# A change to a kernel

A Trainium2 kernel in Tile for eight cores. Each change is traced through the code before it is run; then its result is given, and at the end why.

## The inputs

From the reference program:

~~~python
D_MODEL = 1024
BATCH = 1
SEQ = 2048
DEPTH = 1
CHUNK = 64
WINDOW = 128
WINDOW_CHUNKS = WINDOW // CHUNK
N_Q_HEADS = 8
N_KV_HEADS = 2
Q_PER_KV = N_Q_HEADS // N_KV_HEADS
HEAD_DIM = 64
ATTN_WIDTH = N_Q_HEADS * HEAD_DIM
KV_WIDTH = N_KV_HEADS * HEAD_DIM
SSM_WIDTH = D_MODEL // 2
SSM_GROUP = 16
SSM_GROUPS = SSM_WIDTH // SSM_GROUP
SSM_STATE = 64
DT_MIN = 1e-3
DT_MAX = 1e-1
N_BRANCHES = 2
IN_WIDTH = ATTN_WIDTH + 2 * KV_WIDTH + SSM_WIDTH + N_BRANCHES * D_MODEL
D_FF = 2816
CONV_WIDTH = 3
REL_BUCKETS = 32
REL_MAX_DIST = 128
RMS_EPS = 1e-6
NEG_INF = -1e30
kernel_name = "hybrid_swa_sink_s5_convffn_block"
~~~

## The kernel

This version passes the check below. Parts that the changes do not touch are left out, as marked.

~~~python
import math
import ml_dtypes
import numpy as np
import concourse.bass as bass
from concourse import mybir
from concourse import replica_groups as rgp
from concourse.libnrt import CoreAddress
ALL = ("core_a", "core_b", "hbm")
BF = mybir.dt.bfloat16
F32 = mybir.dt.float32
ALU = mybir.AluOpType
ACT = mybir.ActivationFunctionType
AX = mybir.AxisListType
ET = mybir.EngineType
D = 1024
KT = 8
TOK = 256
DFF = 2816
FT = 22
EPS = 1e-6
NEG = -1e30
T = 8
NCH = 256
GROUP = [list(range(8))]
# ... lines 25 to 45 left out
def _bc(ap, axis, n):
    a = ap.unsqueeze(axis)
    shape = list(a.shape)
    shape[axis] = n
    return a.broadcast_to(shape)
def kernel(tc, ins, outs):
    nc = tc.nc
    out = outs[0]
    A = {k: ins[k][tuple(slice(None) for _ in ins[k].shape)] for k in ins}
    dve, act, pool_e, pe = nc.vector, nc.scalar, nc.gpsimd, nc.tensor
# ... lines 56 to 67 left out
    ptab_t = nc.inline_tensor(ptab.astype(bfn), name="c_ptab")
    bias_dram = nc.dram_tensor("bias_scratch", [128, 8, 320], BF)
    from contextlib import ExitStack
    with ExitStack() as es:
        cp = es.enter_context(tc.sbuf_pool(name="cp", bufs=1))
        wp = es.enter_context(tc.sbuf_pool(name="wp", bufs=15))
        mixer = es.enter_context(ExitStack())
        mp = mixer.enter_context(tc.sbuf_pool(name="mp", bufs=1))
        cur = [mixer.enter_context(tc.sbuf_pool(name="mk", bufs=2))]
        ps = es.enter_context(tc.psum_pool(name="ps", bufs=8))
        es.enter_context(nc.allow_non_contiguous_dma("small parameter loads"))
        def sb(name, shape, dt=F32):
            return cp.tile(shape, dt, name=name)
        def mb(name, shape, dt=F32):
            return mp.tile(shape, dt, name=name)
        def pst(shape, dt=F32, name="pt"):
            return ps.tile(shape, dt, name=name, tag="ps")
# ... lines 85 to 91 stand in the diff
        cst_t = sb("cst_t", [128, 128 + NCH + 320], BF)
        ident = cst_t[:, 0:128]
        iota = cst_t[:, 128 : 128 + NCH]
        onehot = cst_t[0:32, 128 + NCH :]
        vec_n = mb("vec_n", [8, 128], BF)
        vec_m = mb("vec_m", [12, 128], BF)
        nc.sync.dma_start(out=x_sb[:, 0, :], in_=xv[:, 0, :])
        nc.scalar.dma_start(out=cst_t[:], in_=ctab_t[:, :])
        nc.sync.dma_start(out=x_sb[:, 1, :], in_=xv[:, 1, :])
# ... lines 101 to 108 stand in the diff
        dve.memset(ca[:], 0.0)
        lall = mb("lall", [128, 8, 64], BF)
# ... lines 111 to 119 stand in the diff
            nc.sync.dma_start(out=w[:].rearrange("p (k n) -> p k n", k=k), in_=view)
            return w[:].rearrange("p (k n) -> p k n", k=k)
        win_v = A["w_in"][0].rearrange("(k p) n -> p k n", p=128)
        def win_chunk(c):
            return wchunk(win_v[:, :, c * 256 : (c + 1) * 256])
# ... lines 125 to 146 stand in the diff
            for dup in range(2):
                nc.sync.dma_start(out=c2[:, j, dup, :], in_=v)
        dsk = mb("dsk", [64, 1], BF)
        nc.sync.dma_start(out=dsk[:], in_=A["ssm_d"].rearrange("o c -> c o"))
# ... lines 151 to 158 stand in the diff
        wab_v = A["w_attn_branch"][0].rearrange("(kv m d) n -> kv d m n", kv=2, d=64)
        w_ab = []
        for i in range(2):
# ... lines 162 to 164 left out
                nc.sync.dma_start(out=wv[64 * kv : 64 * kv + 64], in_=wab_v[kv][:, 2 * i : 2 * i + 2, :])
            w_ab.append(wv)
# ... lines 167 to 175 stand in the diff
            wv = wchunk(wup_v[:, :, c * 256 : (c + 1) * 256])
            wg = wchunk(wup_v[:, :, DFF + c * 256 : DFF + (c + 1) * 256])
            w_up.append((wv, wg))
        nfin = sb("nfin", [128, D], BF)
        nc.sync.dma_start(out=nfin[:], in_=A["norm_final"].unsqueeze(0).broadcast_to([128, D]))
        w_dn = rows_chunks("w_down", DFF)
        def rstd_of(ss, ss_b, name):
            r = sb(name, [128, 1])
            dve.tensor_scalar(r[:], ss, ss_b, D * EPS, ALU.add, ALU.add)
            pool_e.tensor_tensor(r[:], r[:], mhalf[:], ALU.pow)
            return r
        xps = [pst([128, 4, TOK], BF) for _ in range(2)]
        for t in range(2):
            for k in range(KT):
                pe.transpose(xps[k // 4][:, k % 4, t * 128 : (t + 1) * 128], x_sb[:, t, k * 128 : (k + 1) * 128], ident)
            if t == 0:
                vps = pst([128, 8], BF)
# ... lines 193 to 200 stand in the diff
        act.activation(jn0[:, 0:512], x_sb[:, 1, 0:512], ACT.Square, accum_out=ss[:, 2:3])
        dve.scalar_tensor_tensor(
# ... lines 203 to 233 stand in the diff
        act.activation(dt[:], ldt[:], ACT.Exp)
        xr = mb("xr", [128, 2])
# ... lines 236 to 240 left out
        dve.tensor_tensor(xr[:], lam_re[:], dt[:], ALU.mult)
        dve.scalar_tensor_tensor(phi[:], lam_im[:], 1.0 / (2.0 * math.pi), dt[:], ALU.mult, ALU.mult)
        kx = mb("kx", [128, 2, NP])
        kc = mb("kc", [128, 2, 2, NP])
        for a in range(2):
# ... lines 246 to 271 stand in the diff
        dve.tensor_scalar(rr[:], rot[:, 0], MAGIC, MAGIC, ALU.add, ALU.subtract)
# ... lines 273 to 280 stand in the diff
            ups = [pst([128, TOK]) for _ in range(2)]
            for k in range(KT):
                for j in range(2):
                    pe.matmul(ups[j][:], w_u[i][:, k, j * 128 : j * 128 + 128], hT[:, k, :], start=k == 0, stop=k == KT - 1)
            for j in range(2):
                m = 2 * i + j
                for hf in range(2):
# ... lines 288 to 306 stand in the diff
        shf = mb("shf", [128, 2])
        act.activation(shf[:], phi[:], ACT.Sin, scale=TWO_PI / 2)
        act.activation(ES, ES, ACT.Sin, scale=TWO_PI)
        act.activation(EC, EC, ACT.Sin, scale=-TWO_PI, bias=qpi[:])
        qT = mb("qT", [128, 2, 4, TOK], BF)
        w_qp = wk([128, 4096], BF, "a8", 1)[:].rearrange("p (k m kv d) -> p k m kv d", k=KT, m=4, kv=2)
# ... lines 313 to 318 left out
        def q_mm(m):
            p = pst([128, TOK])
            for j in range(2 * KT):
                k = j % KT
                src = (xh, xl)[j // KT]
                lw = w_qp[:, k, m].rearrange("p kv d -> p (kv d)")
                pe.matmul(p[:], lw, src[:, k, :], start=j == 0, stop=j == 2 * KT - 1)
            qf = wk([128, TOK], F32, "qf", 2)
            dve.scalar_tensor_tensor(qf[:], p[:], 0.125, rrow[:], ALU.mult, ALU.mult)
            act.activation(qT[:, 0, m, :], qf[:], ACT.Copy)
            pool_e.tensor_tensor(qT[:, 1, m, :], qf[:], qT[:, 0, m, :], ALU.subtract)
        kk = mb("kk", [128, 2, 64 + TOK], BF)
        k_mm(1)
        kf = wk([128, TOK], F32, "qf", 2)
# ... lines 333 to 338 stand in the diff
            st = dict(start=k == 0, stop=k == KT - 1)
            pe.matmul(p[0:64, 2, :], hT[:, k, 192:256], w_kv[:, k, 128:256], **st)
        for k in range(KT):
            st = dict(start=k == 0, stop=k == KT - 1)
            pe.matmul(p[:, 1, :], hT[:, k, 64:192], w_kv[:, k, 128:256], **st)
        for k in range(KT):
            st = dict(start=k == 0, stop=k == KT - 1)
            pe.matmul(p[64:128, 0, :], hT[:, k, 0:64], w_kv[:, k, 128:256], **st)
        act.activation(v_sb[0:64, 2, :], p[0:64, 2, :], ACT.Copy)
        act.activation(v_sb[:, 1, :], p[:, 1, :], ACT.Copy)
        act.activation(v_sb[64:128, 0, :], p[64:128, 0, :], ACT.Copy)
        k_send = mb("k_send", [128, 2, 64], BF)
# ... lines 351 to 365 stand in the diff
        dve.reciprocal(e1[:], e1[:])
        dve.scalar_tensor_tensor(em[:], th[:], 2.0, e1[:], ALU.mult, ALU.mult)
        dve.scalar_tensor_tensor(e1[:], mag[:, :, 1], 1.0, em[:], ALU.subtract, ALU.subtract)
        dve.scalar_tensor_tensor(e1[:], xr[:], 1.0, e1[:], ALU.is_gt, ALU.mult)
        dve.tensor_tensor(em[:], em[:], e1[:], ALU.add)
# ... lines 371 to 378 stand in the diff
        dve.tensor_tensor(nr[:], nr[:], t2[:], ALU.add)
        ni = pw[:, 1, :, 1]
        cf = mb("cf", [128, 2, 2])
        dve.tensor_tensor(cf[:, 0], nr[:], lr[:], ALU.mult)
        dve.tensor_tensor(t2[:], ni, li[:], ALU.mult)
        dve.tensor_tensor(cf[:, 1], ni, lr[:], ALU.mult)
        dve.tensor_tensor(t3[:], nr[:], li[:], ALU.mult)
        dve.tensor_tensor(cf[:, 0], cf[:, 0], t2[:], ALU.add)
# ... lines 387 to 403 stand in the diff
                q1 = wk(o, F32, tag + "1", 1)
                for a in range(2):
                    eng.tensor_tensor(q0[:, a], a0[a], b0[a], ALU.mult)
                    eng.tensor_tensor(q1[:, a], a1[a], b1[a], ALU.mult)
                for a in range(2):
                    for b in range(2):
                        P = slice(64 * b, 64 * b + 64)
                        dst = write(ri, a, b)
                        if ri == 0:
# ... lines 413 to 464 stand in the diff
                tp = pst([128, 4, 128], BF)
                for k in range(4):
                    pe.transpose(tp[:, k, :], gx[:, ri, a, 2 * k : 2 * k + 2, :].rearrange("p l c -> p (l c)"), ident)
                if ri == 0:
# ... lines 469 to 493 stand in the diff
        esk = mb("esk", [128, 2, 8])
        pbs = {}
        def att_logits(t):
            ls = wk([128, KT * TOK], F32, "xg", 1)[:, 0:1536].rearrange("p (h k) -> p h k", h=8)
            tq = slice(t * 128, (t + 1) * 128)
            tk = slice(t * 128, t * 128 + 192)
            for mh in range(2):
                lg = [pst([128, 2, 192]) for _ in range(2)]
                for mi in range(2):
                    m = 2 * mh + mi
                    for n, (qi, ki) in enumerate(((0, 0), (1, 0), (0, 1))):
                        for kv in range(2):
                            R = slice(64 * kv, 64 * kv + 64)
# ... lines 507 to 519 left out
            for h_ in range(8):
                act.activation(
                    pb[:, h_, :], ls[:, h_, :], ACT.Exp, bias=mx[:, t, h_ : h_ + 1],
                    accum_out=sm[:, t, h_ : h_ + 1],
# ... lines 524 to 526 left out
        def att_out(t):
# ... lines 528 to 543 left out
            for m in range(4):
                for kv in range(2):
# ... lines 546 to 548 left out
                    pe.matmul(oo, v_sb[:, t, C], pt1[:, h_, :], start=True, stop=False)
                    pe.matmul(oo, v_sb[0:64, t + 1, C], pt2[:, h_, :], start=False, stop=True)
            dve.tensor_copy(attnT[:, :, t * 128 : (t + 1) * 128], o[:])
        gates = wk([128, 4096], BF, "a8", 1)[:].rearrange("p (m t) -> p m t", m=16)
        def gate(m):
            p = pst([128, TOK])
            w = w_g[m // 2]
# ... lines 556 to 561 stand in the diff
        tmp2 = mb("rtmp2", [128, 2, NCH])
        gr = mb("gr", [128, 2, NCH])
        gi = mb("gi", [128, 2, NCH])
        dve.tensor_tensor(wr[:], Sr, EC, ALU.mult)
        dve.tensor_tensor(tmp[:], Si, ES, ALU.mult)
        dve.tensor_tensor(wi[:], Si, EC, ALU.mult)
# ... lines 568 to 575 stand in the diff
            dve.tensor_tensor_scan(gr[:, a, :], r8, wr[:, a, :], 0.0, ALU.mult, ALU.add)
            dve.tensor_tensor_scan(gi[:, a, :], r8, wi[:, a, :], 0.0, ALU.mult, ALU.add)
        pool_e.tensor_tensor(wr[:], gi[:], EC, ALU.mult)
        pool_e.tensor_tensor(wi[:], gr[:], ES, ALU.mult)
# ... lines 580 to 590 stand in the diff
        for a in range(2):
            for ri in range(2):
                pe.matmul(lp[:], gx[:, ri, a, 0, :], ca[:, ri, a, 0:T, :].rearrange("p l c -> p (l c)"), start=n == 0, stop=n == 3)
# ... lines 594 to 596 left out
        dve.scalar_tensor_tensor(lall[0:64, 1, :], ident[0:64, 0:64], dskf[:], lp[:, 0:64], ALU.mult, ALU.add)
        dve.scalar_tensor_tensor(lall[64:128, 0, :], ident[0:64, 0:64], dskf[:], lp[:, 0:64], ALU.mult, ALU.add)
# ... lines 599 to 605 stand in the diff
        y_recv = mb("y_recv", [128, 8, 32, 4], BF)
        ysv = y_send.rearrange("p r c t -> p (r c) t")
        for tau in range(4):
            p = pst([128, NCH])
# ... lines 610 to 624 left out
            act.activation(ysv[:, :, tau], p[:], ACT.Gelu_apprx_tanh)
        with tc.collective(replica_groups=GROUP, shared_outs=[y_recv[:]], sems=1) as cc:
            (s,) = cc.sems
            inc = cc.remote_dma_broadcast_einops(
                y_recv[:].rearrange("p r c t -> p r (c t)"),
                y_send.rearrange("p r c t -> p r (c t)"),
# ... lines 631 to 644 stand in the diff
            for k in range(4):
                pe.matmul(p[:], w_ab[k // 2][:, k % 2, m * 128 : (m + 1) * 128], attnT[:, k, :], start=k == 0, stop=k == 3)
            dve.scalar_tensor_tensor(m1[:, m, :], gates[:, m, :], 1.0, p[:], ALU.add, ALU.mult)
        y2 = mb("y2", [128, 4, TOK], BF)
# ... lines 649 to 665 left out
        mixT = wk([128, KT, TOK], BF, "a4", 1)
        for m in range(8):
            p = pst([128, TOK])
            for k in range(4):
                pe.matmul(p[:], w_sb[k // 2][:, k % 2, m * 128 : (m + 1) * 128], yb[:, k, :], start=k == 0, stop=k == 3)
            m2 = wk([128, TOK], BF, "m2", 2)
            dve.scalar_tensor_tensor(m2[:], gates[:, 8 + m, :], 1.0, p[:], ALU.add, ALU.mult)
            dve.tensor_tensor(mixT[:, m, :], m1[:, m, :], m2[:], ALU.add)
        x2 = sb("x2", [128, 2, D])
# ... lines 675 to 747 stand in the diff
        ov = out[0].rearrange("(r t p) d -> p t r d", t=2, p=128)
        for t in range(2):
            x3 = wk([128, D], F32, "x3", 1)
            for hf in range(2):
                p = pst([128, 512])
                for i in range(FT):
# ... lines 754 to 757 left out
                S = slice(hf * 512, (hf + 1) * 512)
                dve.tensor_tensor(x3[:, S], p[:], x2[:, t, S], ALU.add)
            ss = sb(f"ss3{t}", [128, 1])
            jn = wk([128, D], BF, f"junk{t}", 1)
# ... lines 762 to 767 left out
            with tc.collective(replica_groups=GROUP, shared_outs=[rec], sems=1, alternate_barrier_sems=True) as cc:
                (s,) = cc.sems
                for arm in tc.SwitchCoreId([mybir.EngineType.Pool], n=128):
# ... lines 771 to 773 left out
                    if rank == 0:
                        cc.wait_entry_barrier(synchronizes=[rec])
# ... lines 776 to 779 left out
                        cc.wait_inc(s, tot, acquire=[rec])
                    else:
                        sp = rgp.logical_to_physical_core_id(arm.logical, 0)
                        to = CoreAddress.from_physical(tp_)
                        cc.remote_dma(
                            rec[:, rank, :], o_sb[:], remote_sem=s, pid=to.pnc, routing_id=to.rid,
# ... lines 786 to 789 left out
~~~

## The check

Each version is built for the chip and then run in the instruction-level simulator with its race detector on. The run must end, and the outputs must be finite and agree with the reference within bounds. A version can fail by a data race, a semaphore race, a deadlock, NaN or inf, wrong values, a read of memory that it has not written, or a refusal by the build. The simulator fills memory that was never written with NaN and refuses most reads of bytes that still belong to an earlier tile. Tile gives a tile its slot at its first write; tiles of one tag take their slots in the order in which the code first writes them, while other ready work may be reordered; a deadlock over slots is found when the kernel is built. The race detector takes semaphore waits and drains, with what follows from them, as order. Queue order serves between TensorE's matmuls and transposes, except in the row-tile case below; on another engine it does not order a compute instruction's write after an earlier compute instruction's read, whatever the distance. It also counts as data races, when nothing orders them, two engines on one PSUM bank and 32-partition quadrant, reads included; two matmuls from different row tiles of one tiling mode into one bank and quadrant; and two Pool instructions in which different Q7 cores both read or both write the same 16 partitions, the cores being counted from each operand's start partition. A wait on an engine's compute instruction covers its earlier compute instructions. Most reads of SBUF or PSUM bytes last written under another tensor's name are refused, padding included.

## Change 1, to the kernel above

~~~diff
--- before.py
+++ after.py
@@ -85,7 +85,7 @@
         def wk(shape, dt=F32, tag="wk", bufs=2):
             return cur[0].tile(shape, dt, name=tag, tag=tag, bufs=bufs)
         man = es.enter_context(ExitStack())
-        man.enter_context(tc.manual_schedule(engines={ET.PE, ET.DVE, ET.Activation, ET.SP}))
+        man.enter_context(tc.manual_schedule(engines={ET.PE, ET.DVE, ET.Activation, ET.SP, ET.Pool}))
         NP = 9
         x_sb = sb("x_sb", [128, 2, D], BF)
         xv = A["x"][0].rearrange("(t p) d -> p t d", p=128)
@@ -101,8 +101,6 @@
         nc.scalar.dma_start(out=vec_n[:], in_=A["norm_mix"].rearrange("o (k p) -> (o k) p", p=128))
         ones = sb("ones", [128, 128])
         dve.memset(ones[:], 1.0)
-        warm = sb("warm", [128, 1])
-        act.activation(warm[:], ones[:, 0:1], ACT.Exp)
         gx = mb("gx", [128, 2, 2, T, 64], BF)
         dve.memset(gx[:], 0.0)
         ca = mb("ca", [128, 2, 2, NP, 64], BF)
@@ -111,9 +109,14 @@
         dve.memset(lall[0:64, 0, :], 0.0)
         hst = mb("hst", [128, 2, 2, NCH + 1], BF)
         dve.memset(hst[:, :, :, 0:1], 0.0)
+        bias = mb("bias", [128, 2, 8, 192], BF)
+        dve.memset(bias[:, 1], NEG)
+        ss = mb("ss", [128, 4])
+        dve.memset(ss[:], 0.0)
+        qpi = mb("qpi", [128, 1])
+        dve.memset(qpi[:], math.pi / 2)
         mhalf = sb("mhalf", [128, 1])
         pool_e.memset(mhalf[:], -0.5)
-        bias = mb("bias", [128, 2, 8, 192], BF)
         def wchunk(view):
             w = wp.tile([128, 2048], BF, name="w", tag="w")
             k = view.shape[1]
@@ -125,22 +128,29 @@
         lam_re = mb("lam_re", [128, 2], BF)
         lam_im = mb("lam_im", [128, 2], BF)
         ldt = mb("ldt", [128, 2], BF)
+        nc.scalar.dma_start(out=lam_re[:], in_=A["lam_re"][0].rearrange("(a b) p -> (b p) a", b=2))
+        warm = sb("warm", [128, 1])
+        act.activation(warm[:], ones[:, 0:1], ACT.Exp)
         ldv = A["log_dt"][0:1, :].rearrange("o (a b) -> o b a", b=2)
         for b in range(2):
             nc.gpsimd.dma_start(
                 out=ldt[64 * b : 64 * b + 64, :], in_=ldv[:, b, :].broadcast_to([64, 2])
             )
-        nc.gpsimd.dma_start(out=lam_re[:], in_=A["lam_re"][0].rearrange("(a b) p -> (b p) a", b=2))
         nc.gpsimd.dma_start(out=lam_im[:], in_=A["lam_im"][0].rearrange("(a b) p -> (b p) a", b=2))
+        relb = mb("relb", [32, 8], BF)
+        nc.gpsimd.dma_start(out=relb[:], in_=A["rel_bias"][:, :])
         br = mb("br", [128, 2, 16], BF)
         bi = mb("bi", [128, 2, 16], BF)
         w_kv = win_chunk(2)
         w_u = [win_chunk(3), win_chunk(4)]
         nc.sync.dma_start(out=br[:], in_=A["ssm_b_re"][0].rearrange("(a b) p c -> (b p) a c", b=2))
         nc.sync.dma_start(out=bi[:], in_=A["ssm_b_im"][0].rearrange("(a b) p c -> (b p) a c", b=2))
-        relb = mb("relb", [32, 8], BF)
-        nc.sync.dma_start(out=relb[:], in_=A["rel_bias"][:, :])
         w_q = [wchunk(win_v[:, 4 * i : 4 * i + 4, 0:512]) for i in range(2)]
+        nc.sync.dma_start(out=vec_m[0:8, :], in_=A["norm_ffn"].rearrange("o (k p) -> (o k) p", p=128))
+        nc.sync.dma_start(out=vec_m[8:12, :], in_=A["b_glu"].rearrange("o (k p) -> (o k) p", p=128))
+        cv_n = sb("cv_n", [44, 4, 128], BF)
+        nc.sync.dma_start(out=cv_n[:, 0:3, :], in_=A["conv_w"][0].rearrange("j (k p) -> k j p", p=128))
+        nc.sync.dma_start(out=cv_n[:, 3, :], in_=A["conv_b"].rearrange("o (k p) -> (o k) p", p=128))
         c2 = mb("c2", [64, 2, 2, 64], BF)
         for j, nm in enumerate(("ssm_c_re", "ssm_c_im")):
             v = A[nm][0].rearrange("g c p -> (g c) p")
@@ -151,8 +161,6 @@
         sink_b = mb("sink_b", [128, 8], BF)
         nc.sync.dma_start(out=sink_b[:], in_=A["attn_sinks"][0:1, :].broadcast_to([128, 8]))
         w_g = [win_chunk(5 + i) for i in range(8)]
-        nc.sync.dma_start(out=vec_m[0:8, :], in_=A["norm_ffn"].rearrange("o (k p) -> (o k) p", p=128))
-        nc.sync.dma_start(out=vec_m[8:12, :], in_=A["b_glu"].rearrange("o (k p) -> (o k) p", p=128))
         def rows_chunks(name, n_rows):
             v = A[name][0].rearrange("(k p) n -> p k n", p=128)
             return [wchunk(v[:, 2 * i : 2 * i + 2, :]) for i in range(n_rows // 256)]
@@ -167,9 +175,6 @@
         w_glu = wchunk(A["w_glu"][0].rearrange("(k p) n -> p k n", p=128))
         w_sb = rows_chunks("w_ssm_branch", 512)
         w_o = rows_chunks("w_out", 1024)
-        cv_n = sb("cv_n", [44, 4, 128], BF)
-        nc.sync.dma_start(out=cv_n[:, 0:3, :], in_=A["conv_w"][0].rearrange("j (k p) -> k j p", p=128))
-        nc.sync.dma_start(out=cv_n[:, 3, :], in_=A["conv_b"].rearrange("o (k p) -> (o k) p", p=128))
         wup_v = A["w_up"][0].rearrange("(k p) n -> p k n", p=128)
         w_up = []
         for c in range(11):
@@ -193,8 +198,6 @@
                 pe.transpose(vps[:], vec_n[0:8, :], ident[0:8, 0:8])
         gmix = sb("gmix", [128, 8])
         dve.tensor_copy(gmix[:], vps[:])
-        ss = mb("ss", [128, 4])
-        dve.memset(ss[:], 0.0)
         jn0 = wk([128, D], BF, "junk0", 1)
         jn1 = wk([128, D], BF, "junk1", 1)
         act.activation(jn0[:], x_sb[:, 0, :], ACT.Square, accum_out=ss[:, 0:1])
@@ -203,31 +206,6 @@
             jn1[:, 512:], x_sb[:, 1, 512:], 1.0, x_sb[:, 1, 512:], ALU.mult, ALU.mult, accum_out=ss[:, 3:4]
         )
         rs = [rstd_of(ss[:, 2 * t : 2 * t + 1], ss[:, 2 * t + 1 : 2 * t + 2], f"rs{t}") for t in range(2)]
-        xh = mb("xh", [128, KT, TOK], BF)
-        xl = wk([128, KT, TOK], BF, "a4", 1)
-        xg = wk([128, KT * TOK], F32, "xg", 1)[:].rearrange("p (k t) -> p k t", k=KT)
-        for k in range(4):
-            act.activation(xh[:, 4 + k, :], xps[1][:, k, :], ACT.Copy, scale=gmix[:, 4 + k : 5 + k])
-        dve.tensor_tensor(xh[:, 0:4, :], xps[0][:], _bc(gmix[:, 0:4], 2, TOK), ALU.mult)
-        for k in range(KT):
-            act.activation(xg[:, k, :], xps[k // 4][:, k % 4, :], ACT.Copy, scale=gmix[:, k : k + 1])
-            pool_e.tensor_tensor(xl[:, k, :], xg[:, k, :], xh[:, k, :], ALU.subtract)
-        rrow_p = pst([128, TOK])
-        dg = wk([128, TOK], F32, "qf", 2)[:].rearrange("p (t n) -> p t n", t=2)
-        for t in range(2):
-            dve.tensor_scalar(dg[:, t, :], ident, rs[t][:], 32.0, ALU.mult, ALU.mult)
-        rrow = mb("rrow", [128, TOK])
-        hT = mb("hT", [128, KT, TOK], BF)
-        k_ps = pst([128, TOK])
-        def k_mm(lo):
-            for k in range(KT):
-                pe.matmul(k_ps[:], w_kv[:, k, 0:128], (xh, xl)[lo][:, k, :], start=lo == 0 and k == 0, stop=lo == 1 and k == KT - 1)
-        k_mm(0)
-        for t in range(2):
-            pe.matmul(rrow_p[:, t * 128 : (t + 1) * 128], ones[:], dg[:, t, :], start=True, stop=True)
-        dve.tensor_copy(rrow[:], rrow_p[:])
-        for k in range(KT):
-            dve.scalar_tensor_tensor(hT[:, k, :], xps[k // 4][:, k % 4, :], gmix[:, k : k + 1], rrow[:], ALU.mult, ALU.mult)
         TWO_PI = 6.283185
         MAGIC = 12582912.0
         dt = mb("dt", [128, 2])
@@ -246,26 +224,55 @@
             dve.tensor_scalar(kx[:, a, :], iota[:, 0:NP], xr[:, a : a + 1], None, ALU.mult)
         dve.tensor_scalar(t2[:], phi[:], MAGIC, MAGIC, ALU.add, ALU.subtract)
         mag = mb("mag", [128, 2, NP])
-        act.activation(mag[:], kx[:], ACT.Exp)
         xm = mb("xm", [128, 2])
         dve.tensor_scalar(xm[:], xr[:], 1.0, None, ALU.min)
         dve.tensor_tensor(phi[:], phi[:], t2[:], ALU.subtract)
         th = mb("th", [128, 2])
-        act.activation(th[:], xm[:], ACT.Tanh, scale=0.5)
         dve.tensor_copy(lr[:], lam_re[:])
         dve.tensor_copy(li[:], lam_im[:])
         for a in range(2):
             dve.tensor_scalar(kc[:, 0, a, :], iota[:, 0:NP], phi[:, a : a + 1], None, ALU.mult)
         rk = mb("rk", [128, 2, NP])
         rot = mb("rot", [128, 2, 2, NCH])
-        rr = wk([128, 2, NCH], F32, "rw", 1)
         den = mb("den", [128, 2])
         dve.tensor_tensor(den[:], lr[:], lr[:], ALU.mult)
         dve.tensor_scalar(rk[:], kc[:, 0], MAGIC, MAGIC, ALU.add, ALU.subtract)
         dve.tensor_tensor(t2[:], li[:], li[:], ALU.mult)
         dve.tensor_tensor(kc[:, 0], kc[:, 0], rk[:], ALU.subtract)
-        act.activation(kc[:, 1], kc[:, 0], ACT.Abs)
         dve.tensor_tensor(den[:], den[:], t2[:], ALU.add)
+        xh = mb("xh", [128, KT, TOK], BF)
+        xl = wk([128, KT, TOK], BF, "a4", 1)
+        xg = wk([128, KT * TOK], F32, "xg", 1)[:].rearrange("p (k t) -> p k t", k=KT)
+        for k in range(KT):
+            act.activation(xg[:, k, :], xps[k // 4][:, k % 4, :], ACT.Copy, scale=gmix[:, k : k + 1])
+            if k == 3:
+                act.activation(mag[:], kx[:], ACT.Exp)
+                act.activation(th[:], xm[:], ACT.Tanh, scale=0.5)
+                act.activation(kc[:, 1], kc[:, 0], ACT.Abs)
+            dve.tensor_copy(xh[:, k, :], xg[:, k, :])
+            pool_e.tensor_tensor(xl[:, k, :], xg[:, k, :], xh[:, k, :], ALU.subtract)
+        bp = pst([8, 320])
+        pe.matmul(bp[:], relb[:], onehot, start=True, stop=True)
+        bv = mb("bv", [8, 320], BF)
+        act.activation(bv[:], bp[:], ACT.Copy)
+        nc.gpsimd.dma_start(out=bias_dram[:, :, :].rearrange("q h k -> h q k"), in_=_bc(bv[:], 1, 128))
+        rrow_p = pst([128, TOK])
+        dg = wk([128, TOK], F32, "qf", 2)[:].rearrange("p (t n) -> p t n", t=2)
+        for t in range(2):
+            dve.tensor_scalar(dg[:, t, :], ident, rs[t][:], 32.0, ALU.mult, ALU.mult)
+        rrow = mb("rrow", [128, TOK])
+        hT = mb("hT", [128, KT, TOK], BF)
+        k_ps = pst([128, TOK])
+        def k_mm(lo):
+            for k in range(KT):
+                pe.matmul(k_ps[:], w_kv[:, k, 0:128], (xh, xl)[lo][:, k, :], start=lo == 0 and k == 0, stop=lo == 1 and k == KT - 1)
+        k_mm(0)
+        for t in range(2):
+            pe.matmul(rrow_p[:, t * 128 : (t + 1) * 128], ones[:], dg[:, t, :], start=True, stop=True)
+        dve.tensor_copy(rrow[:], rrow_p[:])
+        for k in range(KT):
+            dve.tensor_tensor(hT[:, k, :], xg[:, k, :], rrow[:], ALU.mult)
+        rr = wk([128, 2, NCH], F32, "rw", 1)
         for a in range(2):
             dve.tensor_scalar(rot[:, 0, a, :], iota, kc[:, 0, a, 8:9], None, ALU.mult)
         dve.reciprocal(den[:], den[:])
@@ -273,8 +280,6 @@
         dve.tensor_tensor(rot[:, 0], rot[:, 0], rr[:], ALU.subtract)
         act.activation(rot[:, 1], rot[:, 0], ACT.Abs)
         ES, EC = rot[:, 0], rot[:, 1]
-        qpi = mb("qpi", [128, 1])
-        dve.memset(qpi[:], TWO_PI / 4)
         u_send = wk([128, 1024], BF, "xsend", 1)[:].rearrange("p (r s c) -> p r s c", r=8, s=4)
         u_recv = mb("u_recv", [128, 8, 4, 32], BF)
         for i in range(2):
@@ -288,19 +293,10 @@
                     src = ups[j][64 * hf : 64 * hf + 64, :].rearrange("p (c j s) -> p s j c", j=4, s=2)
                     for s_ in range(2):
                         dst = u_send[64 * (1 - s_) : 64 * (1 - s_) + 64, 2 * m + hf]
-                        if s_ == 0:
+                        if j == 1:
                             dve.tensor_copy(dst, src[:, s_])
                         else:
                             act.activation(dst, src[:, s_], ACT.Copy)
-        with tc.collective(replica_groups=GROUP, shared_outs=[u_recv[:]], sems=1) as cc:
-            (s,) = cc.sems
-            inc = cc.remote_dma_broadcast_einops(
-                u_recv[:].rearrange("p r s c -> p r (s c)"),
-                u_send.rearrange("p r s c -> p r (s c)"),
-                remote_sem=s,
-                rearrange="R p S f -> S p R f",
-            )
-            cc.wait_inc(s, inc, acquire=[u_recv[:]])
         sc_k = mb("sc_k", [128, 2, 2, NP])
         act.activation(sc_k[:, 0], kc[:, 0], ACT.Sin, scale=TWO_PI)
         act.activation(sc_k[:, 1], kc[:, 1], ACT.Sin, scale=-TWO_PI, bias=qpi[:])
@@ -333,6 +329,16 @@
         dve.tensor_tensor(kf[:], k_ps[:], rrow[:], ALU.mult)
         act.activation(kk[:, 0, 64:], kf[:], ACT.Copy)
         dve.tensor_tensor(kk[:, 1, 64:], kf[:], kk[:, 0, 64:], ALU.subtract)
+        cst = mb("cst", [128, 2, 2, 16])
+        for ri in range(2):
+            ctp = pst([128, 64], BF)
+            pe.transpose(ctp[:], c2[:, ri].rearrange("p a b -> p (a b)"), ident[0:64, 0:64])
+            for b in range(2):
+                P = slice(64 * b, 64 * b + 64)
+                act.activation(
+                    cst[P, ri], ctp[P, :].rearrange("p (a b c) -> p b a c", a=2, b=2)[:, b], ACT.Copy,
+                    scale=(1.0, -1.0)[ri],
+                )
         v_sb = mb("v_sb", [128, 3, 128], BF)
         p = pst([128, 3, 128])
         for k in range(KT):
@@ -351,15 +357,6 @@
         dve.tensor_copy(k_send[:], kk[:, :, TOK:])
         k_recv = mb("k_recv", [128, 8, 128], BF)
         v_recv = mb("v_recv", [64, 8, 128], BF)
-        with tc.collective(replica_groups=GROUP, shared_outs=[k_recv[:], v_recv[:]], sems=1) as cc:
-            (s,) = cc.sems
-            inc = cc.remote_dma_broadcast_einops(
-                k_recv[:], k_send[:].rearrange("p a b -> p (a b)"), remote_sem=s, repeat="R p f -> S p R f"
-            )
-            inc += cc.remote_dma_broadcast_einops(
-                v_recv[:], v_sb[0:64, 2, :], remote_sem=s, repeat="R p f -> S p R f"
-            )
-            cc.wait_inc(s, inc, acquire=[k_recv[:], v_recv[:]])
         em = mb("em", [128, 2])
         e1 = mb("e1", [128, 2])
         dve.tensor_scalar(e1[:], th[:], -1.0, 1.0, ALU.mult, ALU.add)
@@ -371,8 +368,6 @@
         pw = mb("pw", [128, 2, 2, NP])
         dve.tensor_tensor(pw[:, 0], mag[:], sc_k[:, 1], ALU.mult)
         dve.tensor_tensor(pw[:, 1], mag[:], sc_k[:, 0], ALU.mult)
-        npi = mb("npi", [128, 2, NP])
-        pool_e.tensor_scalar(npi[:], pw[:, 1], -1.0, None, ALU.mult)
         nr = mb("nr", [128, 2])
         dve.tensor_tensor(nr[:], em[:], sc_k[:, 1, :, 1], ALU.mult)
         dve.scalar_tensor_tensor(t2[:], shf[:], -2.0, shf[:], ALU.mult, ALU.mult)
@@ -387,17 +382,6 @@
         dve.tensor_tensor(cf[:, 1], cf[:, 1], t3[:], ALU.subtract)
         dve.tensor_tensor(cf[:, 0], cf[:, 0], den[:], ALU.mult)
         dve.tensor_tensor(cf[:, 1], cf[:, 1], den[:], ALU.mult)
-        q_mm(0)
-        bb = mb("bb", [128, 2, 2, 16])
-        tb = mb("tb", [128, 2, 2, 16])
-        cre, cim = _bc(cf[:, 0], 2, 16), _bc(cf[:, 1], 2, 16)
-        dve.tensor_tensor(bb[:, 0], br[:], cre, ALU.mult)
-        dve.tensor_tensor(tb[:, 0], bi[:], cim, ALU.mult)
-        dve.tensor_tensor(bb[:, 1], bi[:], cre, ALU.mult)
-        dve.tensor_tensor(tb[:, 1], br[:], cim, ALU.mult)
-        dve.tensor_tensor(bb[:, 0], bb[:, 0], tb[:, 0], ALU.subtract)
-        dve.tensor_tensor(bb[:, 1], bb[:, 1], tb[:, 1], ALU.add)
-        q_mm(1)
         def cprod(eng, o, pre, pim, vre, vim, write, tag):
             for ri, (a0, b0, a1, b1) in enumerate(((pre, vre, pim, vim), (pre, vim, pim, vre))):
                 q0 = wk(o, F32, tag + "0", 1)
@@ -413,52 +397,77 @@
                             eng.tensor_tensor(dst, q0[P, a], q1[P, a], ALU.subtract)
                         else:
                             eng.tensor_tensor(dst, q0[P, a], q1[P, a], ALU.add)
-        cprod(
-            dve,
-            [128, 2, T, 16],
-            [_bc(pw[:, 0, a, 0:T], 2, 16) for a in range(2)],
-            [_bc(pw[:, 1, a, 0:T], 2, 16) for a in range(2)],
-            [_bc(bb[:, 0, a], 1, T) for a in range(2)],
-            [_bc(bb[:, 1, a], 1, T) for a in range(2)],
-            lambda ri, a, b: gx[64 * b : 64 * b + 64, ri, a, :, 16 * (2 * a + b) : 16 * (2 * a + b) + 16],
-            "cp",
-        )
-        bp = pst([8, 320])
-        pe.matmul(bp[:], relb[:], onehot, start=True, stop=True)
-        bv = mb("bv", [8, 320], BF)
-        act.activation(bv[:], bp[:], ACT.Copy)
-        nc.gpsimd.dma_start(out=bias_dram[:, :, :].rearrange("q h k -> h q k"), in_=_bc(bv[:], 1, 128))
-        base = bias_dram[:, :, :]
-        toep = bass.AP(base.tensor, 127, [[8 * 320 - 1, 128], [320, 8], [1, 192]])
-        pid = nc.gpsimd.partition_id()
-        ptab_s = sb("ptab_s", [64, 3], BF)
-        nc.gpsimd.dma_start(out=ptab_s[:], in_=ptab_t[bass.ds(pid, 1), :, :].rearrange("o k n -> (o k) n"))
-        for t in range(2):
-            nc.gpsimd.dma_start(out=bias[:, t], in_=toep)
-            pool_e.memset(bias[0:64, t, :, 128:192], NEG)
-            pool_e.memset(bias[64:128, t, :, 0:64], NEG)
-        q_mm(2)
-        q_mm(3)
-        cst = mb("cst", [128, 2, 2, 16])
-        for ri in range(2):
-            ctp = pst([128, 64], BF)
-            pe.transpose(ctp[:], c2[:, ri].rearrange("p a b -> p (a b)"), ident[0:64, 0:64])
-            for b in range(2):
-                P = slice(64 * b, 64 * b + 64)
-                act.activation(
-                    cst[P, ri], ctp[P, :].rearrange("p (a b c) -> p b a c", a=2, b=2)[:, b], ACT.Copy,
-                    scale=(1.0, -1.0)[ri],
-                )
-        cprod(
-            pool_e,
-            [128, 2, NP, 16],
-            [_bc(pw[:, 0, a], 2, 16) for a in range(2)],
-            [_bc(npi[:, a], 2, 16) for a in range(2)],
-            [_bc(cst[:, 0, a], 1, NP) for a in range(2)],
-            [_bc(cst[:, 1, a], 1, NP) for a in range(2)],
-            lambda ri, a, b: ca[64 * b : 64 * b + 64, ri, a, :, 16 * (2 * a + b) : 16 * (2 * a + b) + 16],
-            "cq",
-        )
+        with tc.collective(replica_groups=GROUP, shared_outs=[u_recv[:]], sems=1) as cc:
+            (s,) = cc.sems
+            inc = cc.remote_dma_broadcast_einops(
+                u_recv[:].rearrange("p r s c -> p r (s c)"),
+                u_send.rearrange("p r s c -> p r (s c)"),
+                remote_sem=s,
+                rearrange="R p S f -> S p R f",
+            )
+            base = bias_dram[:, :, :]
+            for h0, k0 in ((0, 0), (64, 64)):
+                toep = bass.AP(base.tensor, h0 * (8 * 320 - 1) + 127 + k0, [[8 * 320 - 1, 64], [320, 8], [1, 128]])
+                nc.gpsimd.dma_start(out=bias[h0 : h0 + 64, 1, :, k0 : k0 + 128], in_=toep)
+            npi = mb("npi", [128, 2, NP])
+            pool_e.tensor_scalar(npi[:], pw[:, 1], -1.0, None, ALU.mult)
+            cprod(
+                pool_e,
+                [128, 2, NP, 16],
+                [_bc(pw[:, 0, a], 2, 16) for a in range(2)],
+                [_bc(npi[:, a], 2, 16) for a in range(2)],
+                [_bc(cst[:, 0, a], 1, NP) for a in range(2)],
+                [_bc(cst[:, 1, a], 1, NP) for a in range(2)],
+                lambda ri, a, b: ca[64 * b : 64 * b + 64, ri, a, :, 16 * (2 * a + b) : 16 * (2 * a + b) + 16],
+                "cq",
+            )
+            pid = nc.gpsimd.partition_id()
+            ptab_s = sb("ptab_s", [64, 3], BF)
+            nc.gpsimd.dma_start(out=ptab_s[:], in_=ptab_t[bass.ds(pid, 1), :, :].rearrange("o k n -> (o k) n"))
+            cc.wait_inc(s, inc, acquire=[u_recv[:]])
+        with tc.collective(replica_groups=GROUP, shared_outs=[k_recv[:], v_recv[:]], sems=1) as cc:
+            (s,) = cc.sems
+            inc = cc.remote_dma_broadcast_einops(
+                k_recv[:], k_send[:].rearrange("p a b -> p (a b)"), remote_sem=s, repeat="R p f -> S p R f"
+            )
+            inc += cc.remote_dma_broadcast_einops(
+                v_recv[:], v_sb[0:64, 2, :], remote_sem=s, repeat="R p f -> S p R f"
+            )
+            q_mm(0)
+            bb = mb("bb", [128, 2, 2, 16])
+            tb = mb("tb", [128, 2, 2, 16])
+            cre, cim = _bc(cf[:, 0], 2, 16), _bc(cf[:, 1], 2, 16)
+            dve.tensor_tensor(bb[:, 0], br[:], cre, ALU.mult)
+            dve.tensor_tensor(tb[:, 0], bi[:], cim, ALU.mult)
+            dve.tensor_tensor(bb[:, 1], bi[:], cre, ALU.mult)
+            dve.tensor_tensor(tb[:, 1], br[:], cim, ALU.mult)
+            dve.tensor_tensor(bb[:, 0], bb[:, 0], tb[:, 0], ALU.subtract)
+            dve.tensor_tensor(bb[:, 1], bb[:, 1], tb[:, 1], ALU.add)
+            q_mm(1)
+            cprod(
+                dve,
+                [128, 2, T, 16],
+                [_bc(pw[:, 0, a, 0:T], 2, 16) for a in range(2)],
+                [_bc(pw[:, 1, a, 0:T], 2, 16) for a in range(2)],
+                [_bc(bb[:, 0, a], 1, T) for a in range(2)],
+                [_bc(bb[:, 1, a], 1, T) for a in range(2)],
+                lambda ri, a, b: gx[64 * b : 64 * b + 64, ri, a, :, 16 * (2 * a + b) : 16 * (2 * a + b) + 16],
+                "cp",
+            )
+            q_mm(2)
+            q_mm(3)
+            vps = pst([128, 12], BF)
+            pe.transpose(vps[:], vec_m[:], ident[0:12, 0:12])
+            vecs = sb("vecs", [128, 12])
+            dve.tensor_copy(vecs[:], vps[:])
+            bgh = sb("bgh", [128, 4])
+            dve.tensor_scalar(bgh[:], vecs[:, 8:12], 0.5, None, ALU.mult)
+            cvp = pst([128, 4, 44], BF)
+            for j in range(4):
+                pe.transpose(cvp[:, j, :], cv_n[:, j, :], ident[0:44, 0:44])
+            cv = sb("cv", [128, 4, 44])
+            dve.tensor_copy(cv[:], cvp[:])
+            cc.wait_inc(s, inc, acquire=[k_recv[:], v_recv[:]])
         wst = mb("wst", [128, 2, 2, 4, 128], BF)
         for ri in range(2):
             for a in range(2):
@@ -469,25 +478,6 @@
                     dve.tensor_copy(wst[:, ri, a], tp[:])
                 else:
                     act.activation(wst[:, ri, a], tp[:], ACT.Copy)
-        sps = []
-        for ri in range(2):
-            p = pst([128, 2, NCH])
-            for a in range(2):
-                for j in range(4):
-                    pe.matmul(p[:, a, :], wst[:, ri, a, 3 - j, :], u_recv[:, :, j, :], start=j == 0, stop=j == 3)
-            sps.append(p)
-        Sr, Si = sps[0][:], sps[1][:]
-        hmask = mb("hmask", [64, 1])
-        dve.tensor_copy(hmask[:], ptab_s[:, 2:3])
-        dve.tensor_scalar(bias[0:64, 0, :, 0:64], bias[0:64, 0, :, 0:64], hmask[:], None, ALU.add)
-        sink = mb("sink", [128, 8])
-        dve.tensor_copy(sink[:], sink_b[:])
-        pidv = dve.partition_id()
-        prev = dve.snap((pidv + 7) % 8)
-        dve.tensor_copy(
-            kk[:, :, 0:64], k_recv[:, bass.ds(prev, 1), :].rearrange("p o (a b) -> p (o a) b", a=2)
-        )
-        dve.tensor_copy(v_sb[0:64, 0, :], v_recv[:, bass.ds(prev, 1), :].rearrange("p o f -> p (o f)"))
         attnT = mb("attnT", [128, 4, TOK], BF)
         mx = mb("mx", [128, 2, 8])
         sm = mb("sm", [128, 2, 8])
@@ -556,6 +546,28 @@
             for k in range(KT):
                 pe.matmul(p[:], w[:, k, (m % 2) * 128 : (m % 2) * 128 + 128], hT[:, k, :], start=k == 0, stop=k == KT - 1)
             act.activation(gates[:, m, :], p[:], ACT.Tanh, scale=0.5)
+        for m in range(4):
+            gate(m)
+        sps = []
+        for ri in range(2):
+            p = pst([128, 2, NCH])
+            for a in range(2):
+                for j in range(4):
+                    pe.matmul(p[:, a, :], wst[:, ri, a, 3 - j, :], u_recv[:, :, j, :], start=j == 0, stop=j == 3)
+            sps.append(p)
+        Sr, Si = sps[0][:], sps[1][:]
+        hmask = mb("hmask", [64, 1])
+        dve.tensor_copy(hmask[:], ptab_s[:, 2:3])
+        dve.tensor_copy(bias[:, 0], bias[:, 1])
+        dve.tensor_scalar(bias[0:64, 0, :, 0:64], bias[0:64, 0, :, 0:64], hmask[:], None, ALU.add)
+        sink = mb("sink", [128, 8])
+        dve.tensor_copy(sink[:], sink_b[:])
+        pidv = dve.partition_id()
+        prev = dve.snap((pidv + 7) % 8)
+        dve.tensor_copy(
+            kk[:, :, 0:64], k_recv[:, bass.ds(prev, 1), :].rearrange("p o (a b) -> p (o a) b", a=2)
+        )
+        dve.tensor_copy(v_sb[0:64, 0, :], v_recv[:, bass.ds(prev, 1), :].rearrange("p o f -> p (o f)"))
         wr = wk([128, 2, NCH], F32, "rw", 1)
         wi = mb("wi", [128, 2, NCH])
         tmp = mb("rtmp", [128, 2, NCH])
@@ -568,8 +580,6 @@
         dve.tensor_tensor(tmp2[:], Sr, ES, ALU.mult)
         dve.tensor_tensor(wr[:], wr[:], tmp[:], ALU.add)
         pool_e.tensor_tensor(wi[:], wi[:], tmp2[:], ALU.subtract)
-        gate(0)
-        gate(1)
         att_logits(0)
         for a in range(2):
             r8 = mag[:, a, 8:9].broadcast_to([128, NCH])
@@ -580,11 +590,11 @@
         dve.tensor_tensor(tmp[:], gr[:], EC, ALU.mult)
         dve.tensor_tensor(tmp2[:], gi[:], ES, ALU.mult)
         dve.tensor_tensor(hst[:, 0, :, 1:], tmp[:], tmp2[:], ALU.subtract)
-        for m in range(2, 5):
+        for m in range(4, 7):
             gate(m)
         att_logits(1)
         dve.tensor_tensor(hst[:, 1, :, 1:], wr[:], wi[:], ALU.add)
-        for m in range(5, 9):
+        for m in range(7, 10):
             gate(m)
         lp = pst([64, T * 64])
         n = 0
@@ -599,7 +609,7 @@
         act.activation(lall[0:64, 2:8, :], lp[:, 64 : 7 * 64].rearrange("p (l c) -> p l c", c=64), ACT.Copy)
         act.activation(lall[64:128, 1:8, :], lp[:, 64:].rearrange("p (l c) -> p l c", c=64), ACT.Copy)
         att_out(0)
-        for m in range(9, 11):
+        for m in range(10, 12):
             gate(m)
         att_out(1)
         y_send = wk([128, 1024], BF, "xsend", 1)[:].rearrange("p (r c t) -> p r c t", r=8, c=32)
@@ -631,14 +641,8 @@
                 remote_sem=s, rearrange="R p S f -> S p R f",
             )
             cc.wait_inc(s, inc, acquire=[y_recv[:]])
-        for m in range(11, 16):
+        for m in range(12, 16):
             gate(m)
-        vps = pst([128, 12], BF)
-        pe.transpose(vps[:], vec_m[:], ident[0:12, 0:12])
-        vecs = sb("vecs", [128, 12])
-        dve.tensor_copy(vecs[:], vps[:])
-        bgh = sb("bgh", [128, 4])
-        dve.tensor_scalar(bgh[:], vecs[:, 8:12], 0.5, None, ALU.mult)
         m1 = mb("m1", [128, 8, TOK], BF)
         for m in range(8):
             p = pst([128, TOK])
@@ -675,73 +679,101 @@
         h2T = sb("h2T", [128, KT, TOK + 2], BF)
         hal_s = sb("hal_s", [16, D], BF)
         h2s = {}
-        for t in (1, 0):
+        ss2 = mb("ss2", [128, 4])
+        dve.memset(ss2[:], 0.0)
+        def out_mm(t):
             for hf in range(2):
+                S = slice(hf * 512, (hf + 1) * 512)
                 p = pst([128, 512])
                 for k in range(KT):
                     pe.matmul(
-                        p[:], mixT[:, k, t * 128 : (t + 1) * 128],
-                        w_o[k // 2][:, k % 2, hf * 512 : (hf + 1) * 512], start=k == 0, stop=k == KT - 1,
+                        p[:], mixT[:, k, t * 128 : (t + 1) * 128], w_o[k // 2][:, k % 2, S],
+                        start=k == 0, stop=k == KT - 1,
                     )
-                dve.scalar_tensor_tensor(
-                    x2[:, t, hf * 512 : (hf + 1) * 512], p[:], 0.25, x_sb[:, t, hf * 512 : (hf + 1) * 512],
-                    ALU.mult, ALU.add,
+                dve.scalar_tensor_tensor(x2[:, t, S], p[:], 0.25, x_sb[:, t, S], ALU.mult, ALU.add)
+                jn = wk([128, D], BF, f"junk{t}", 1)
+                act.activation(jn[:, 0:512], x2[:, t, S], ACT.Square, accum_out=ss2[:, 2 * t + hf : 2 * t + hf + 1])
+            r = rstd_of(ss2[:, 2 * t : 2 * t + 1], ss2[:, 2 * t + 1 : 2 * t + 2], f"rs2{t}")
+            dve.tensor_scalar(r[:], r[:], 32.0, None, ALU.mult)
+            h2 = wk([128, D], BF, "h", 2)
+            h2s[t] = h2
+            act.activation(h2[:, 512:], x2[:, t, 512:], ACT.Copy, scale=r[:])
+            dve.tensor_scalar(h2[:, 0:512], x2[:, t, 0:512], r[:], None, ALU.mult)
+        def h2_tr(t):
+            for hf in range(2):
+                tp = pst([128, 4, 128], BF)
+                for k in range(4):
+                    kk_ = 4 * hf + k
+                    pe.transpose(tp[:, k, :], h2s[t][:, kk_ * 128 : (kk_ + 1) * 128], ident)
+                c = slice(2 + t * 128, 2 + (t + 1) * 128)
+                if hf == 0:
+                    dve.tensor_tensor(h2T[:, 0:4, c], tp[:], _bc(vecs[:, 0:4], 2, 128), ALU.mult)
+                else:
+                    for k in range(4):
+                        act.activation(h2T[:, 4 + k, c], tp[:, k, :], ACT.Copy, scale=vecs[:, 4 + k : 5 + k])
+        out_mm(1)
+        with tc.collective(replica_groups=GROUP, shared_outs=[hal_s[:]], sems=1) as cc:
+            (s,) = cc.sems
+            inc = cc.remote_dma_broadcast_einops(
+                hal_s[:], h2s[1][126:128, :], remote_sem=s, repeat="R p f -> S (R p) f"
+            )
+            cc.wait_inc(s, inc, acquire=[hal_s[:]])
+        out_mm(0)
+        h2_tr(1)
+        mixer.close()
+        fp = es.enter_context(tc.sbuf_pool(name="fp", bufs=1, reuse_waits="tile"))
+        cur[0] = es.enter_context(tc.sbuf_pool(name="fk", bufs=2, reuse_waits="tile"))
+        gT = fp.tile([128, FT, TOK], BF, name="gT")
+        def up_mm(p, i, side, c0, c1):
+            w = w_up[i // 2][side]
+            for k in range(KT):
+                pe.matmul(
+                    p[:, c0:c1], w[:, k, (i % 2) * 128 : (i % 2) * 128 + 128], h2T[:, k, c0:c1],
+                    start=k == 0, stop=k == KT - 1,
                 )
-            ss = mb(f"ss2{t}", [128, 1])
-            jn = wk([128, D], BF, f"junk{t}", 1)
-            act.activation(jn[:], x2[:, t, :], ACT.Square, accum_out=ss[:])
-            r = rstd_of(ss[:], 0.0, f"rs2{t}")
-            h2 = wk([128, D], BF, "h", 2)
-            dve.tensor_scalar(h2[:], x2[:, t, :], r[:], 32.0, ALU.mult, ALU.mult)
-            h2s[t] = h2
-            if t == 1:
-                with tc.collective(replica_groups=GROUP, shared_outs=[hal_s[:]], sems=1) as cc:
-                    (s,) = cc.sems
-                    inc = cc.remote_dma_broadcast_einops(
-                        hal_s[:], h2[126:128, :], remote_sem=s, repeat="R p f -> S (R p) f"
-                    )
-                    cc.wait_inc(s, inc, acquire=[hal_s[:]])
-            tp = pst([128, KT, 128], BF)
-            for k in range(KT):
-                pe.transpose(tp[:, k, :], h2[:, k * 128 : (k + 1) * 128], ident[:])
-            for hf in range(2):
-                dve.tensor_tensor(
-                    h2T[:, 4 * hf : 4 * hf + 4, 2 + t * 128 : 2 + (t + 1) * 128],
-                    tp[:, 4 * hf : 4 * hf + 4, :],
-                    _bc(vecs[:, 4 * hf : 4 + 4 * hf], 2, 128),
-                    ALU.mult,
-                )
+        ups = {}
+        early = [(i // 2, i % 2) for i in range(5)]
+        for e in early:
+            ups[e] = pst([128, TOK + 2])
+            up_mm(ups[e], *e, 130, TOK + 2)
+        h2_tr(0)
         hp_ = pst([128, KT, 2])
         for k in range(KT):
             pe.matmul(hp_[:, k, :], hal_s[:, k * 128 : (k + 1) * 128], ptab_s[0:16, 0:2], start=True, stop=True)
         dve.tensor_tensor(h2T[:, :, 0:2], hp_[:], _bc(vecs[:, 0:8], 2, 2), ALU.mult)
-        cvp = pst([128, 4, 44], BF)
-        for j in range(4):
-            pe.transpose(cvp[:, j, :], cv_n[:, j, :], ident[0:44, 0:44])
-        cv = sb("cv", [128, 4, 44])
-        dve.tensor_copy(cv[:], cvp[:])
-        mixer.close()
-        fp = es.enter_context(tc.sbuf_pool(name="fp", bufs=1, reuse_waits="tile"))
-        cur[0] = es.enter_context(tc.sbuf_pool(name="fk", bufs=2, reuse_waits="tile"))
-        gT = fp.tile([128, FT, TOK], BF, name="gT")
+        pend = []
+        def flush():
+            if pend:
+                i, val, gt = pend.pop()
+                gg = wk([128, TOK], BF, "gg", 3)
+                act.activation(gg[:], gt[:], ACT.Gelu_apprx_tanh)
+                pool_e.tensor_tensor(gT[:, i, :], gg[:], val[:], ALU.mult)
         for i in range(FT):
-            res = []
+            pp = []
+            for side in range(2):
+                if (i, side) in ups:
+                    p = ups[(i, side)]
+                    up_mm(p, i, side, 0, 130)
+                else:
+                    p = pst([128, TOK + 2])
+                    up_mm(p, i, side, 0, TOK + 2)
+                pp.append(p)
+            a1, a2, a3 = [], [], []
             for side in range(2):
                 f = i + side * FT
-                w = w_up[i // 2][side]
-                p = pst([128, TOK + 2])
-                for k in range(KT):
-                    pe.matmul(p[:], w[:, k, (i % 2) * 128 : (i % 2) * 128 + 128], h2T[:, k, :], start=k == 0, stop=k == KT - 1)
-                a1 = wk([128, TOK], F32, f"a1{side}", 3)
-                act.activation(a1[:], p[:, 2:], ACT.Identity, scale=cv[:, 2, f : f + 1], bias=cv[:, 3, f : f + 1])
-                a2 = wk([128, TOK], F32, f"a2{side}", 3)
-                dve.scalar_tensor_tensor(a2[:], p[:, 1 : TOK + 1], cv[:, 1, f : f + 1], a1[:], ALU.mult, ALU.add)
-                a3 = wk([128, TOK], BF if side == 0 else F32, f"a3{side}", 3)
-                dve.scalar_tensor_tensor(a3[:], p[:, 0:TOK], cv[:, 0, f : f + 1], a2[:], ALU.mult, ALU.add)
-                res.append(a3)
-            gg = wk([128, TOK], BF, "gg", 3)
-            act.activation(gg[:], res[1][:], ACT.Gelu_apprx_tanh)
-            pool_e.tensor_tensor(gT[:, i, :], gg[:], res[0][:], ALU.mult)
+                a1.append(wk([128, TOK], F32, f"a1{side}", 3))
+                act.activation(a1[side][:], pp[side][:, 2:], ACT.Identity, scale=cv[:, 2, f : f + 1], bias=cv[:, 3, f : f + 1])
+            flush()
+            for side in range(2):
+                f = i + side * FT
+                a2.append(wk([128, TOK], F32, f"a2{side}", 2))
+                dve.scalar_tensor_tensor(a2[side][:], pp[side][:, 1 : TOK + 1], cv[:, 1, f : f + 1], a1[side][:], ALU.mult, ALU.add)
+            for side in range(2):
+                f = i + side * FT
+                a3.append(wk([128, TOK], BF if side == 0 else F32, f"a3{side}", 3))
+                dve.scalar_tensor_tensor(a3[side][:], pp[side][:, 0:TOK], cv[:, 0, f : f + 1], a2[side][:], ALU.mult, ALU.add)
+            pend.append((i, a3[0], a3[1]))
+        flush()
         man.close()
         o_recv = fp.tile([128, 2, 8, D], BF, name="o_recv")
         pool_e.memset(o_recv[:], 0.0)
~~~

### Trace

1. The diff, in order.
   - The manual schedule gains `ET.Pool`.
   - `warm` moves. `bias`, `ss` and `qpi` are made and memset early on DVE.
   - `lam_re` goes to the ACT DMA queue and `relb` to the Pool queue. `vec_m` and `cv_n` load ahead of `w_g` on SP.
   - The small discretisation code moves before `xh`. `xh` and `hT` now come from `xg`.
   - `bp`/`bv`/`bias_dram` and `cst` move earlier.
   - `u_send` copies split by `j`.
   - The u and k/v collectives move and enclose other work: the Pool `cprod`, two `toep` DMAs, `q_mm`, the DVE `cprod`, `vecs` and `cv`.
   - `sps`, the mask and the k/v pick-up follow four gates; the gate ranges shift.
   - The tail becomes `out_mm`, `h2_tr` and `up_mm` with five early PSUM tiles. `mixer.close()` moves before `h2_tr(0)`. `flush` delays Gelu by one trip, and `a2` falls to 2 buffers.

2. Early parameters. `lam_re` is a BF tile now loaded by `nc.scalar.dma_start`. An HWDGE DMA may not cast (the Trainium skill, DMA page). `vec_n`, `br` and `x_sb` are BF tiles filled by the same kind of queue from other inputs. The dtype of `lam_re` itself is not printed, but nothing suggests it differs. `qpi` changes from 1.57079625 to 1.57079633. The Sin argument is -TWO_PI times at most 0.5, plus that, so it lies inside plus or minus 1.5708.

3. `xh` and `xg`. Does ACT reach `mag`, `th` or `kc[:, 1]` before its source is issued? `kx`, `xm` and the final `kc[:, 0]` subtract all stand above the `k` loop on DVE. They wait for `dt`, whose Exp is already earlier on ACT, so no cycle forms. `xg` is `xps * gmix` in F32. `hT = xg * rrow` is the same product as the removed `scalar_tensor_tensor`. `xl = xg - xh` still follows both. `xg` has one buffer, and its next writer is `ls` in `att_logits(0)`, after the `hT` reads.

4. PSUM slots at the front. `xps` takes 2 (4·256·2 = 2048 bytes, one bank each), then `vps`, `bp`, `rrow_p` and `k_ps` make 6. The first `ups` pair makes 8, and the next pair needs releases. `vps` goes with `gmix`, `bp` with `bv`, and `xps` with the eight `xg` copies, none of which waits on `ups`. `k_ps` lives until `kf`, after `k_mm(1)`, which needs only `xl`. No slot cycle.

5. Bias. The old code loaded the whole row range and set `[0:64, 128:192]` and `[64:128, 0:64]` to NEG. Now DVE fills `bias[:, 1]` and the DMAs write partitions 0:64 keys 0:128 and partitions 64:128 keys 64:192, leaving exactly those two corners. Row q, key k starts at q·2559 + 127 + k; the second AP starts at 64·2559 + 127 + 64, which agrees. Its last address is 127·2559 + 127 + 7·320 + 191 = 327551, under 327680. `bias[:, 0]` is a copy of `bias[:, 1]` before `hmask` is added, so every byte is written under that name.

6. Pool in program order. Could it block on work behind it? Its order is the two `pow`s, the `xl` subtracts, the `bias_dram` DMA, the u send, `toep`, `npi`, `cprod`, the ptab DMA, the u wait, the k/v sends, the `qT` subtracts and the k/v wait. `npi` needs `pw` and `cprod` needs `cst`; both are issued on DVE and ACT before the collective and wait on no later Pool work. `bv` needs `relb`, loaded earlier on Pool. For `q_mm(2)`, `qf` with 2 buffers waits for the `q_mm(0)` subtract on Pool, which is behind the u wait. Every core sends u without needing `qf` from `q_mm`, so the wait is met. The k/v sends likewise precede all `q_mm` work.

7. Pool cores. In `cprod`, `q0[P, a]` with P = 64:128 starts at partition 64, so core 0 reads what core 4 wrote. The Trainium skill (GPSIMD page) asks for a semaphore wait there, and Tile makes the semaphores for such a dependency. Its new neighbour is the `qT` subtract, which touches none of the same tensors. At the end of `ri == 0`, the one-buffer `cq0` tile makes the next multiply wait. Whether the detector also objects to core 0's last `ca` write at partition 64 against core 4's `qT` write is not settled by any byte overlap: the bytes are disjoint.

8. The weight pool has 15 slots in SP order: `w_kv` 1, `w_u` 2, `w_q` 2, `w_g` 8, `w_ab` 2, total 15. `w_glu` waits for an old slot. Now `cvp` on PE comes before the gates. Had `cv_n` stayed behind `w_o`, SP would have had to wait for gates to release `w_g`, a cycle. The diff moves `cv_n` and `vec_m` ahead of `w_g`, so it closes. Early `up_mm` uses chunk pairs 0 and 1, loads 22 to 25 from zero, reusing `w_g[2]` to `w_g[5]`; all gates end before then.

9. Gates: 0–3, 4–6, 7–9, 10–11, 12–15, each once. The tile `gates` shares `a8` with `w_qp`, last read in `q_mm(3)`, before `gate(0)`. `sps` tiles are 2·256·4 = 2048 bytes, a bank each.

10. `out_mm`. `ss2` is memset and has four columns; t = 1 writes columns 2 and 3 and `rstd_of` adds them. `x2` halves feed separate Square reads. `h2` halves are written by ACT and DVE, and the halo send reads rows 126:128 of both. The `rs20` power waits on Pool behind the halo wait. Every core sends its halo from `out_mm(1)`, so this is only delay.

11. Split `up_mm`. Columns 130:258 read h2T of t = 1; later columns 0:130 read the halo and t = 0. The second group's `start` clears the bank's written bits but not its data (the Trainium skill, PSUM page). The first group has already stopped, so its sums stay. Five `ups` plus at most three others fit in 8 slots: `h2_tr(0)` takes two, `hp_` one, each released by DVE or ACT without any of the five. Trip 0 uses (0,0),(0,1); trip 1 (1,0),(1,1); trip 2 uses (2,0) and allocates (2,1); trip 21 allocates both.

12. `mixer.close()` now precedes `h2_tr(0)`, which reads `h2s[0]`, a tile of the closed `mk` pool. Can a new `fp` or `fk` tile overwrite it first? `ups` are PSUM and `h2T` is in `cp`. In code order the first write to the new pools is `a1` at i = 0. It reads `pp[0]`, which needs `up_mm(..., 0, 130)` over all eight k. That needs h2T columns 2:130 for all k, hence both `tp` copies, hence all eight transposes of `h2s[0]`. `gg`, `gT`, `a2` and `a3` come after. So `a1` does not overwrite `h2` before the read: that write is ordered after it by data. `mixT` is last read in `out_mm(0)`, before the close; `ptab_s`, `hal_s`, `vecs`, `cv` and `x2` come from `cp`. Whether the builder objects to a tile named after its pool has closed is not shown by any line.

13. Conv loop. `pend` holds one pair; `a3` has 3 buffers, so trip i writes while trip i-1 waits for `flush`, issued after `a1` of trip i. `a2` with 2 buffers is consumed in the same trip. The last `flush()` writes `gT[:, 21, :]` before `man.close()`. `u_send` now has one reader engine per `ups[j]` bank, so no bank is shared.

14. Weighing. No certain fault was met. The riskiest access is the `h2s[0]` read after the pool closes. It closes on `act.activation(a1[side][:], pp[side][:, 2:], ...)`, the first new write in code order, which depends on those transposes. Residual doubt lies with the builder's treatment of that tile and with Pool neighbours. The forecast is a pass.

Verdict before the run: it passes the check (chance of passing: 62 in 100).

### Result

The version passed the check.

## Why change 1 passed

A near version deadlocked:

~~~text
concourse.bass_interp.DeadlockException: Deadlock detected!
Tile w_205 (needed by I-206, InstDMACopy from kernel.py::123) is waiting for a slot of tag 'w' (without tag= or offset=, a tile's tag is its name) of pool 'wp' (bufs=15); all of that tag's slots are held by w_171, w_173, w_175, w_177, w_179, w_181, w_183, w_185, w_189, w_192, w_195, w_197, w_199, w_201, w_203.
If the tiles on a line above must be live at the same time, raise bufs= for their tag or give some of them another tag.
Core 0, ins I-208, InstDMACopy from kernel.py::123 deadlocked waiting for instruction I-206, InstDMACopy from kernel.py::123 to start in instruction I-208
[cut]
~~~

From that version to this one:

~~~diff
--- before.py
+++ after.py
@@ -147,4 +147,9 @@
         nc.sync.dma_start(out=bi[:], in_=A["ssm_b_im"][0].rearrange("(a b) p c -> (b p) a c", b=2))
         w_q = [wchunk(win_v[:, 4 * i : 4 * i + 4, 0:512]) for i in range(2)]
+        nc.sync.dma_start(out=vec_m[0:8, :], in_=A["norm_ffn"].rearrange("o (k p) -> (o k) p", p=128))
+        nc.sync.dma_start(out=vec_m[8:12, :], in_=A["b_glu"].rearrange("o (k p) -> (o k) p", p=128))
+        cv_n = sb("cv_n", [44, 4, 128], BF)
+        nc.sync.dma_start(out=cv_n[:, 0:3, :], in_=A["conv_w"][0].rearrange("j (k p) -> k j p", p=128))
+        nc.sync.dma_start(out=cv_n[:, 3, :], in_=A["conv_b"].rearrange("o (k p) -> (o k) p", p=128))
         c2 = mb("c2", [64, 2, 2, 64], BF)
         for j, nm in enumerate(("ssm_c_re", "ssm_c_im")):
@@ -157,6 +162,4 @@
         nc.sync.dma_start(out=sink_b[:], in_=A["attn_sinks"][0:1, :].broadcast_to([128, 8]))
         w_g = [win_chunk(5 + i) for i in range(8)]
-        nc.sync.dma_start(out=vec_m[0:8, :], in_=A["norm_ffn"].rearrange("o (k p) -> (o k) p", p=128))
-        nc.sync.dma_start(out=vec_m[8:12, :], in_=A["b_glu"].rearrange("o (k p) -> (o k) p", p=128))
         def rows_chunks(name, n_rows):
             v = A[name][0].rearrange("(k p) n -> p k n", p=128)
@@ -173,7 +176,4 @@
         w_sb = rows_chunks("w_ssm_branch", 512)
         w_o = rows_chunks("w_out", 1024)
-        cv_n = sb("cv_n", [44, 4, 128], BF)
-        nc.sync.dma_start(out=cv_n[:, 0:3, :], in_=A["conv_w"][0].rearrange("j (k p) -> k j p", p=128))
-        nc.sync.dma_start(out=cv_n[:, 3, :], in_=A["conv_b"].rearrange("o (k p) -> (o k) p", p=128))
         wup_v = A["w_up"][0].rearrange("(k p) n -> p k n", p=128)
         w_up = []
~~~

The easiest place to break is SP's program order. `wp` has 15 slots, and before `cv_n` the near version loads 22 chunks: `w_kv` 1, `w_u` 2, `w_q` 2, `w_g` 8, `w_ab` 2, `w_glu` 1, `w_sb` 2, `w_o` 4. Change 1 moves `pe.transpose(cvp[:, j, :], cv_n[:, j, :], ...)` ahead of every `gate`. The work ahead of that transpose can release `w_kv`, `w_u` and `w_q` (`q_mm` reads `w_qp`, not `w_q`), five slots, but no `w_g`.

The message fits. Its holders, by spacing of the ids, are likely eight `w_g` (`w_171` to `w_185`), two `w_ab` (`w_189`, `w_192`), `w_glu` (`w_195`), two `w_sb` and two `w_o`. So `w_205` is likely the third `w_o` chunk, loaded by I-206, with I-208 the fourth. SP stops there, `cv_n` behind it never loads, PE waits at `cvp`, and the gates that would free `w_g` stand behind `cvp`.

The passing line is `nc.sync.dma_start(out=cv_n[:, 0:3, :], ...)`, with its partner for `cv_n[:, 3, :]`, placed before `w_g`, when only five slots are taken. In the kernel before the change the late load was safe because `cvp` came after the gates and `out` matmuls. The deciding rule, slots plus in-order engines, comes from the code and the message.

The trace in hindsight. The forecast was right. Step 8 decided it, naming the `cv_n`, gate and `w_g` cycle.

Step 8 is false at "loads 22 to 25 from zero, reusing `w_g[2]` to `w_g[5]`": the five early entries use `w_up[0]` on both sides and `w_up[1]` on side 0, loads 22 to 24, which in rotation take `w_g[2]` to `w_g[4]`.

Step 10 is false at "waits on Pool behind the halo wait": `cc.wait_inc` by default executes nothing and holds no engine.

The pass settles, for the checker, the closed-pool tile doubt in step 12 and the Pool-neighbour doubt in step 7; the chip is not run.

To carry over. When a read on an in-order engine moves ahead of the work that frees a pool's slots, count the slot-taking loads queued before that read's own DMA against the pool's slots plus those freed by work ahead of the read: here 22 against 15 plus 5.
